# A change to a kernel

A Trainium2 kernel in Tile. Each change is traced through the code before it is run; then its result is given, and at the end why.

## The inputs

From the reference program:

~~~python
D_MODEL = 1024
BATCH = 1
SEQ = 1024
DEPTH = 1
DEC_BATCH = 8
DEC_SEQ = 1
PAST_LEN = 4096
PAGE_SIZE = 128
GDN_HEADS = 8
GDN_DK = 128
GDN_DV = 128
GDN_CONV = 4
GDN_CHUNK = 64
GDN_QK = GDN_HEADS * GDN_DK
GDN_V = GDN_HEADS * GDN_DV
GDN_CONV_CH = 2 * GDN_QK + GDN_V
SWA_Q_HEADS = 16
SWA_KV_HEADS = 4
SWA_GROUP = SWA_Q_HEADS // SWA_KV_HEADS
SWA_HD = 64
SWA_Q = SWA_Q_HEADS * SWA_HD
SWA_KV = SWA_KV_HEADS * SWA_HD
WINDOW = 128
D_FF = 2816
FFN_CONV = 3
IN_WIDTHS = (GDN_CONV_CH, GDN_V, GDN_HEADS, GDN_HEADS, SWA_Q, SWA_KV, SWA_KV, D_MODEL, D_MODEL)
IN_WIDTH = GDN_CONV_CH + GDN_V + 2 * GDN_HEADS + SWA_Q + 2 * SWA_KV + 2 * D_MODEL
EPS = 1e-6
kernel_name = "hybrid_gdn_swa_convffn_adaln_step"
_drawn_inputs = setup_inputs
def setup_inputs(seed: int = 0) -> dict:
    key = jax.random.key(seed)
    ks = jax.random.split(key, 32)
    f32 = jnp.float32
    D = D_MODEL
    def nrm(k, shape, s=1.0):
        return jax.random.normal(k, shape, f32) * s
    dt = jnp.exp(jax.random.uniform(ks[12], (DEPTH, GDN_HEADS), f32, math.log(1e-3), math.log(1e-1)))
    return {
        'x_prompt': nrm(ks[0], (BATCH, SEQ, D)),
        'x_sample': nrm(ks[1], (DEC_BATCH, DEC_SEQ, D)),
        'c_prompt': nrm(ks[2], (BATCH, D)),
        'c_sample': nrm(ks[3], (DEC_BATCH, D)),
        'state_gdn_S': nrm(ks[4], (DEPTH, DEC_BATCH, GDN_HEADS, GDN_DK, GDN_DV), 0.1),
        'state_gdn_conv': nrm(ks[5], (DEPTH, DEC_BATCH, GDN_CONV - 1, GDN_CONV_CH)),
        'cache_swa_k': nrm(ks[6], (DEPTH, DEC_BATCH, WINDOW, SWA_KV_HEADS, SWA_HD)),
        'cache_swa_v': nrm(ks[7], (DEPTH, DEC_BATCH, WINDOW, SWA_KV_HEADS, SWA_HD)),
        'state_ffn_conv': nrm(ks[8], (DEPTH, DEC_BATCH, FFN_CONV - 1, D_FF)),
        'w_mod': nrm(ks[9], (DEPTH, D, 6 * D), 0.5 * D ** -0.5),
        'b_mod': nrm(ks[10], (DEPTH, 6 * D), 0.02),
        'norm1_w': 1.0 + nrm(ks[11], (DEPTH, D), 0.05),
        'norm2_w': 1.0 + nrm(ks[13], (DEPTH, D), 0.05),
        'w_in': nrm(ks[14], (DEPTH, D, IN_WIDTH), D ** -0.5),
        'gdn_conv_w': nrm(ks[15], (DEPTH, GDN_CONV, GDN_CONV_CH), GDN_CONV ** -0.5),
        'gdn_a_log': jnp.log(jax.random.uniform(ks[16], (DEPTH, GDN_HEADS), f32, 1.0, 16.0)),
        'gdn_dt_bias': dt + jnp.log(-jnp.expm1(-dt)),
        'gdn_onorm_w': 1.0 + nrm(ks[17], (DEPTH, GDN_DV), 0.05),
        'w_gdn_out': nrm(ks[18], (DEPTH, GDN_V, D), GDN_V ** -0.5),
        'swa_sinks': nrm(ks[19], (DEPTH, SWA_Q_HEADS)),
        'w_swa_out': nrm(ks[20], (DEPTH, SWA_Q, D), SWA_Q ** -0.5),
        'w_o': nrm(ks[21], (DEPTH, D, D), D ** -0.5),
        'w_ffn_gate': nrm(ks[22], (DEPTH, D, D_FF), D ** -0.5),
        'w_ffn_up': nrm(ks[23], (DEPTH, D, D_FF), D ** -0.5),
        'ffn_conv_w': nrm(ks[24], (DEPTH, FFN_CONV, D_FF), FFN_CONV ** -0.5),
        'ffn_conv_b': nrm(ks[25], (DEPTH, D_FF), 0.02),
        'w_ffn_down': nrm(ks[26], (DEPTH, D_FF, D), D_FF ** -0.5),
        'final_norm_w': 1.0 + nrm(ks[27], (D,), 0.05),
    }
def setup_inputs(seed=0):
    import zlib
    import numpy as np
    out = dict(_drawn_inputs(seed))
    spreads = {}
    factors = {'gdn_onorm_w': 8.0, 'swa_sinks': 8.0, 'ffn_conv_b': 8.0}
    for name, (base, spread) in spreads.items():
        noise = np.random.default_rng([zlib.crc32(name.encode()), seed]).standard_normal(out[name].shape)
        drawn = base * np.exp(spread * noise) if base else spread * noise
        out[name] = __import__('jax').numpy.asarray(drawn.astype(out[name].dtype))
    for name, factor in factors.items():
        out[name] = (out[name] * factor).astype(out[name].dtype)
    return out
~~~

## The kernel

This version passes the check below. Parts that the changes do not touch are left out, as marked.

~~~python
from contextlib import ExitStack, nullcontext
from itertools import chain, islice
import concourse.bass as bass
import concourse.tile as tile
from concourse import mybir
from concourse.masks import make_identity
from concourse._compat import with_exitstack
F32 = mybir.dt.float32
F32R = mybir.dt.float32r
U32 = mybir.dt.uint32
AF = mybir.ActivationFunctionType
ALU = mybir.AluOpType
AX = mybir.AxisListType
PSUM = bass.MemoryType.PSUM
DRAM = bass.MemoryType.DRAM
P = 128
NP = 1024
NS = 8
NT = NP + NS
KC = 8
H = 8
NCH = 8
FT = 22
CONV_W = 3072
EPS = 1e-6
NEG = -1e30
PARTS = [(0, 384), (384, 384), (768, 264)]
QUARTERS = [(0, 256), (256, 256), (512, 260), (772, 260)]
HALF = [(0, 512), (512, 520)]
QW = 260
KEPT = {"ident", "ones", "mhalf", "phalf", "vecs", "fcw", "mT", "a2"}
COL_GATE, COL_BETA, COL_SQ = 3072, 4096, 4112
COL_SK, COL_SV, COL_GA, COL_GB = 5136, 5392, 5648, 6672
def bc(ap, dim, n):
    a = ap.unsqueeze(dim)
    shape = list(a.shape)
    shape[dim] = n
    return a.broadcast_to(shape)
def carver(*rooms):
    used = [0] * len(rooms)
    def small(*shape, r=0):
        n = 1
        for x in shape:
            n *= x
        v = rooms[r][:, used[r]:used[r] + n]
        used[r] += n
        letters = "abcd"[:len(shape)]
        return v.rearrange(f"p ({' '.join(letters)}) -> p {' '.join(letters)}", **dict(zip(letters, shape)))
    return small
class Step:
# ... lines 51 to 61 left out
        self.n, self.bufs = 0, {}
# ... lines 63 to 65 left out
    def pool(self, name, bufs, space=None, ctx=None, side=None):
        kw = {} if space is None else {"space": space}
        if side:
            kw["side"] = side
        if space != DRAM:
            kw["reuse_waits"] = "tile"
        return (ctx or self.ctx).enter_context(self.tc.tile_pool(name=name, bufs=bufs, **kw))
    def t(self, pool, shape, tag, dt=F32, bufs=None):
        self.n += 1
        bufs = self.bufs.setdefault((id(pool), tag), bufs)
        kw = {} if bufs is None else {"bufs": bufs}
        return pool.tile(shape, dt, tag=tag, name=f"{tag}_{self.n}", **kw)
    def const(self, shape, name, dt=F32):
        pool = self.cp if name in KEPT else self.cp2
        return pool.tile(shape, dt, tag=name, name=name)
# ... lines 81 to 101 left out
    def power(self, out, in_, expo):
        e = expo[:in_.shape[0], :]
        self.nc.gpsimd.tensor_tensor(out, in_, e.broadcast_to(list(in_.shape)), op=ALU.pow)
    def split(self, hi, lo, x, eng=None):
        self.nc.scalar.activation(hi, x, AF.Copy)
        (eng or self.nc.vector).tensor_tensor(lo, x, hi.bitcast(F32), op=ALU.subtract)
    def load_split(self, pool, shape, src, tags, bufs, raws, home=None):
        raw = self.t(pool, shape, "raw", bufs=raws)
        self.w_load = self.nc.sync.dma_start(raw, src)
        hi, lo = (self.t(home or pool, shape, tag, F32R, bufs=None if home else bufs) for tag in tags)
        self.split(hi, lo, raw, self.lo_engine)
        return hi, lo
    def load_w(self, src, width=P, where=None, tags=("wh", "wl"), home=None):
        pool, bufs, raws = where or self.where
        return self.load_split(pool, [P, KC, width], src.rearrange("(k p) c -> p k c", p=P), tags, bufs, raws, home)
    def win(self, col, width=P, where=None, **kw):
        return self.load_w(self.I["w_in"][0][:, col:col + width], width, where, **kw)
    def project(self, *args, **kw):
        for _ in self.project_steps(*args, **kw):
            pass
# ... lines 122 to 134 left out
    def spaced(self):
        if not self.steps:
            return nullcontext()
        self.at += 1
        i = min(self.at // self.every, len(self.steps))
        return self.tc.issue_after(self.steps[i - 1]) if i else nullcontext()
    def next_mm(self):
        self.turn = (self.turn + 1) % len(self.mm)
        return self.mm[self.turn]
    def mm3(self, ps, whi, wlo, xhi, xlo, first, last, **kw):
        mm = self.nc.tensor.matmul
        mm(ps, whi, xhi, start=first, stop=False, **kw)
        mm(ps, whi, xlo, start=False, stop=False, **kw)
        self.last_mm = mm(ps, wlo, xhi, start=False, stop=last, **kw).ins
    def new_parts(self):
        return [(self.t(self.b1, [P, KC, n], f"b1h{t}", F32R), self.t(self.b1, [P, KC, n], f"b1l{t}", F32R))
                for t, (_, n) in enumerate(PARTS)]
    def transpose(self, out, in_):
        p = in_.shape[0]
        self.nc.tensor.transpose(out, in_, self.ident[:p, :p])
# ... lines 155 to 200 left out
    def late_modulation(self):
        for lo in range(16, 48, 4):
            pool, tags, rtag = self.mod_where
            self.modulation(pool, self.pmf, "mm", lo, tags, rtag)
            yield
# ... lines 206 to 224 left out
    def norm_scale(self, name, sc, w):
        a = self.const([P, KC, 9], name)
        self.nc.vector.scalar_tensor_tensor(a, self.mT[:, sc:sc + 8, :], 1.0, bc(w, 2, 9), op0=ALU.add, op1=ALU.mult)
        return a
    def token_load(self, pool, src, p, tag):
        x = self.t(pool, [P, NP], tag, bufs={"qst": 8, "raw": 2}.get(tag))
        self.x_load = self.nc.sync.dma_start(x[:p, :], src)
        return x, p
    def token_norm(self, pool, x, p):
        nc, sq = self.nc, self.junk
        ss = self.t(pool, [P, 2], "ss", bufs=3)
        nc.scalar.activation(sq[:p, :], x[:p, :], AF.Square, accum_out=ss[:p, 0:1])
        nc.vector.tensor_scalar(ss[:p, 0:1], ss[:p, 0:1], 1.0 / NP, EPS, op0=ALU.mult, op1=ALU.add)
        self.power(ss[:p, 1:2], ss[:p, 0:1], self.mhalf)
        nc.vector.tensor_scalar_mul(x[:p, :], x[:p, :], ss[:p, 1:2])
        return x
    def load_rows(self, pool, t, tags):
        lo, n = PARTS[t]
        xs = [self.token_load(pool, self.I["x_prompt"][0][lo + c:lo + c + P, :], P, tag)
              for c, tag in zip(range(0, n // P * P, P), tags)]
        if n % P:
            xs.append(self.token_load(pool, self.I["x_sample"].rearrange("b s d -> (b s) d"), NS, tags[-1]))
        return xs
    def norm_part(self, pool, xs):
        return [self.token_norm(pool, x, p) for x, p in xs]
# ... lines 250 to 275 left out
        pool_, bufs, raws = self.where
# ... lines 277 to 357 left out
    def attention(self, pool, psum):
# ... lines 359 to 367 left out
        V = self.t(pool, [P, NCH, 256], "V", bufs=1)
# ... lines 369 to 411 left out
    def first_head(self, pool):
        self.kqv0 = self.t(self.dr, [3, P, NP], "kqv0")
        for i, (tile_, tag) in enumerate(((8, "wmh"), (0, "wml"), (16, "vch"))):
            out = self.t(pool, [P, NCH, P], tag)
            self.conv_tile(pool, tile_, out, "raw")
            self.nc.sync.dma_start(self.kqv0[i], out.rearrange("p n i -> p (n i)"))
            yield
    def attention_values(self, pool, psum, i, V, vx):
        w = self.win(COL_SV + i * P)
        out, end = self.value_pair(pool, psum, i, V, vx)
        self.project(w, self.h, out)
        end()
# ... lines 424 to 426 left out
        def v_out(t, ps):
            nc.scalar.copy(vch[:, PARTS[t][0]:PARTS[t][0] + PARTS[t][1]], ps)
        def v_end():
            nc.gpsimd.tensor_copy(vx[:, i, :], vch[:, NP:])
            for c0 in (0, 4):
                tp = self.t(psum, [P, 4, P], "pt")
                for c in range(4):
                    self.transpose(tp[:, c, :], vch[:, (c0 + c) * P:(c0 + c + 1) * P])
                nc.vector.tensor_copy(V[:, c0:c0 + 4, i * P:(i + 1) * P], tp)
        return v_out, v_end
    def key_pair(self, pool, i, kx):
        nc = self.nc
        KH = [self.t(pool, [P, NP], "kh", F32R, bufs=2) for _ in range(2)]
        KL = [self.t(pool, [P, NP], "kl", F32R, bufs=2) for _ in range(2)]
# ... lines 441 to 454 left out
    def attention_keys(self, pool, i, kx):
        keys, k_out = self.key_pair(pool, i, kx)
        self.project(self.win(COL_SK + i * P), self.h, k_out)
        return keys
# ... lines 459 to 461 left out
        def q_out(t, ps):
            lo, n = PARTS[t]
            np_ = min(n, NP - lo)
            for r in range(2):
                a, b = slice(r * 64, r * 64 + 64), slice(64 - r * 64, 128 - r * 64)
                hi = Qp[r][a, lo:lo + np_]
                nc.scalar.activation(hi, ps[a, :np_], AF.Copy, scale=0.125)
                nc.vector.scalar_tensor_tensor(Qp[r][b, lo:lo + np_], ps[a, :np_], 0.125, hi.bitcast(F32),
                                               op0=ALU.mult, op1=ALU.subtract)
            if t == 2:
                nc.vector.tensor_scalar_mul(self.qs[:, qt, :], ps[:, 256:264], 0.125)
        return Qp, q_out
    def attention_queries(self, pool, *tiles):
        Q = []
        for qt in tiles:
            Qp, q_out = self.query_pair(pool, qt)
            Q += Qp
            self.project(self.win(COL_SQ + qt * P), self.h, q_out)
        return Q
# ... lines 481 to 505 left out
    def attention_block(self, pool, psum, g, n, Q, KH, KL, V, sink, ob):
        nc = self.nc
        E = self.t(pool, [P, 4, P], "E", bufs=3)
# ... lines 509 to 673 left out
    def delta_project(self, pa, pool, h):
        K = self.t(pool, [P, NCH, P], "K", bufs=3)
        Q = self.t(pool, [P, NCH, P], "Q", bufs=3)
        V = self.t(pool, [P, NCH, P], "v0", bufs=1)
        for i, (tile_, out) in enumerate(((8 + h, K), (h, Q), (16 + h, V))):
            if h:
                self.conv_tile(pa, tile_, out)
            else:
                self.nc.sync.dma_start(out.rearrange("p n i -> p (n i)"), self.kqv0[i])
            yield
        self.kqv[h] = K, Q, V
    def head_projections(self, pa, pool, h):
        if h + 2 < H:
            yield from self.delta_gate(pa, pool, h)
            yield from self.delta_project(pa, pool, h + 2)
        else:
            yield from self.pieces(24 if h + 1 == H else 12)
    def pieces(self, n):
        for _ in range(n):
            for _ in range(8):
                next(self.filler, None)
            yield
# ... lines 696 to 698 left out
        def load(c):
            x = self.t(pool, [P, NP], "raw")
            w = min(P, NT - c)
            src = I["x_prompt"][0][c:c + P, :] if w == P else I["x_sample"].rearrange("b s d -> (b s) d")
            nc.sync.dma_start(x[:w], src)
            return x
# ... lines 705 to 719 left out
    def delta_gate(self, pa, pool, h):
        nc = self.nc
        sg = self.t(pool, [P, NT], "sg", bufs=1)
        def gate_out(t, ps):
            lo, n = PARTS[t]
            th = self.t(pa, [P, 512], "th", bufs=2)[:, :n]
            nc.scalar.activation(th, ps, AF.Tanh, scale=0.5)
            nc.vector.scalar_tensor_tensor(sg[:, lo:lo + n], th, 1.0, ps, op0=ALU.add, op1=ALU.mult)
        self.project(self.win(COL_GATE + h * P), self.h, gate_out)
        nc.gpsimd.tensor_copy(self.sgs[:, h, :], sg[:, NP:NT])
        self.sg = sg
        yield
    def delta_prepare(self, pool, psum, h):
        nc = self.nc
        K, Q, V = self.kqv[h]
        G = self.t(pool, [P, NCH, P], "G", bufs=1)
# ... lines 736 to 743 left out
        for a, src in ((0, K), (1, Q)):
# ... lines 745 to 762 left out
        A = self.t(pool, [P, NCH, P], "A", bufs=2)
        U = G
# ... lines 765 to 786 left out
    def delta_scan(self, pool, psum, h, prep):
# ... lines 788 to 790 left out
        S = None
        self.steps, self.at, self.every = [], 0, 2
        def step(ins):
            if h + 2 >= H:
                self.steps.append(ins.ins)
        so = self.t(pool, [P, NCH], "so", bufs=2)
        f = self.t(pool, [P, NCH], "f", bufs=2)
        for n in range(NCH):
# ... lines 799 to 822 left out
            S = S2
# ... lines 824 to 845 left out
    def unit_inverse(self, pool, psum, h, U):
# ... lines 847 to 852 left out
        MR = self.t(pool, [P, 16, 16], "MR", bufs=1)
# ... lines 854 to 857 left out
        T = self.t(pool, [P, 8, 16], "T", bufs=1)
# ... lines 859 to 861 left out
        UZ = self.t(pool, [P, NCH, 64], "UZ", bufs=1)
# ... lines 863 to 881 left out
        TT = self.t(pool, [P, 2, NCH, 32], "MR", bufs=1)
# ... lines 883 to 942 left out
    def last_rows(self, pa):
        nc = self.nc
        for c0 in range(0, 24, 4):
            tp = self.t(self.pmm, [11, 4, P], "mm")
            for c in range(4):
                self.transpose(tp[:, c, :], self.zl[:, c0 + c, :])
            zr = self.t(pa, [11, 4 * P], "th")
            nc.scalar.copy(zr, tp.rearrange("r c i -> r (c i)"))
            nc.sync.dma_start(self.O[4][0, 0][:, c0 * P:(c0 + 4) * P], zr[0:3, :])
            nc.sync.dma_start(self.O[5][0][:, 2, c0 * P:(c0 + 4) * P], zr[3:11, :])
            yield
# ... lines 954 to 1045 left out
    def rows_rsqrt(self, small, ps, n, scale, eps):
        nc = self.nc
        r = small(2, r=1)
        nc.vector.tensor_scalar(r[:n, 0:1], ps, scale, eps, op0=ALU.mult, op1=ALU.add)
        self.power(r[:n, 1:2], r[:n, 0:1], self.mhalf)
        dg = small(P, r=1)
        nc.vector.tensor_scalar_mul(dg[:n, :n], self.ident[:n, :n], r[:n, 1:2])
        return dg, n
    def rows_spread(self, dg, n):
        out = self.t(self.psm, [P, n], "mm")
        self.nc.tensor.matmul(out, self.ones[:n, :], dg[:n, :n], start=True, stop=True)
        return out
    def load_part(self, pool, src, t):
        lo, n = PARTS[t]
        hi = self.t(pool, [P, KC, n], f"b2h{t}", F32R, bufs=1)
        lw = self.t(pool, [P, KC, n], f"b2l{t}", F32R, bufs=1)
        raw = lw.bitcast(F32)
        for k in range(0, KC, 2):
            self.nc.sync.dma_start(raw[:, k:k + 2], src[k:k + 2, :, lo:lo + n].rearrange("k p n -> p k n"))
            self.split(hi[:, k:k + 2], lw[:, k:k + 2], raw[:, k:k + 2])
        return hi, lw
    def sigmoid(self, out, ps, th):
        self.nc.scalar.activation(th, ps, AF.Tanh, scale=0.5)
        self.nc.vector.tensor_scalar(out, th, 0.5, 0.5, op0=ALU.mult, op1=ALU.add)
# ... lines 1070 to 1082 left out
    def later(self, f, by=1000000):
        p = self.tc.cur_priority
        self.tc.cur_priority = p + by
        r = f()
        self.tc.cur_priority -= by
        return r
    def gates(self):
# ... lines 1090 to 1094 left out
        for i, (col, dst) in enumerate(tiles):
            w, ahead = ahead or load(i), None
            def out(t, ps):
                lo, n = PARTS[t]
                s = self.t(self.gt[0], [P, 384], self.gt[1], bufs={"gt": 2, "sgx": 3}.get(self.gt[1]))[:, :n]
                nc.scalar.activation(s, ps, AF.Tanh, scale=0.5)
                nc.gpsimd.tensor_scalar(s, s, 0.5, 0.5, op0=ALU.mult, op1=ALU.add)
                nc.sync.dma_start(dst[:, lo:lo + n], s)
            for t in range(3):
                for step in self.project_steps(w, self.h, out, (t,), self.fill_psum):
                    if self.ahead and ahead is None and i < 15:
                        ahead = load(i + 1)
                    yield
    def branches(self, pool, pool2):
        nc, I = self.nc, self.I
        ob = [self.load_part(pool2, self.ob, t) for t in range(3)]
        ub = [self.t(pool, [P, KC, n], f"t{t}", bufs=1) for t, (_, n) in enumerate(PARTS)]
        self.fill_where, self.gt, self.ahead, self.fill_psum = [self.where], (pool, "sgx"), True, None
# ... lines 1113 to 1116 left out
        def yb_out(t, ps):
            nc.vector.tensor_tensor(ub[t][:, j, :], ps, gate(self.sgb, j, t), op=ALU.mult)
        def ya_out(t, ps):
            u, v = ub[t][:, j, :], gate(self.sga, j, t)
            nc.vector.tensor_tensor(v, ps, v, op=ALU.mult)
            nc.vector.tensor_tensor(u, u, v, op=ALU.add)
            r0, n = PARTS[t]
            for q, (lo, m) in enumerate(QUARTERS):
                c, e = max(lo, r0), min(lo + m, r0 + n)
                if c < e:
                    self.split(*(x[:, j, c - lo:e - lo] for x in self.mix[q]), u[:, c - r0:e - r0])
# ... lines 1128 to 1138 left out
        for t in range(3):
            for j in (6, 7):
                self.project(w[j - 6], ob, yb_out, (t,))
            oa[t] = self.load_part(pool2, self.oa, t)
        self.bctx.close()
        self.bm = self.pool("bm", 1, side="right")
        self.mix = [tuple(self.t(self.bm, [P, KC, QW], f"bm{x}{q}", F32R)[:, :, :n] for x in "hl")
                    for q, (_, n) in enumerate(QUARTERS)]
        for j0 in (0, 2, 4, 6):
# ... lines 1148 to 1155 left out
    def gate_part(self, pool, src, t):
        s = self.t(pool, [P, 384], "sgx", bufs=3)[:, :PARTS[t][1]]
        self.nc.sync.dma_start(s, src)
        return s
    def pair_tiles(self, p):
        tags = ("bmh2", "bml2", "pk2", "pk3", "pk4", "pk5", "bmh3") if p else \
            ("bmh0", "bml0", "bmh1", "bml1", "pk6", "pk0", "pk1")
        return [self.room(tag, [P, KC, QW]) for tag in tags]
    def room(self, tag, shape):
        pool = self.bm if tag[0] == "b" else self.pk if int(tag[2]) < 4 else self.pk2
        return self.t(pool, shape, tag, F32R)
    def output_pass(self, pool, q):
        nc = self.nc
        lo, n = QUARTERS[q]
        x1 = self.x1[q // 2][:, :, lo - HALF[q // 2][0]:][:, :, :n]
        def add(t, ps):
            self.add_gated(t, ps, j, 16)
            sq = self.t(pool, [P, QW], "nsq" if j else "nss", bufs=2)[:, :n]
            if q == 3 and j > 4:
                nc.vector.tensor_tensor(sq, x1[:, j, :], x1[:, j, :], op=ALU.mult)
            else:
                nc.scalar.activation(sq, x1[:, j, :], AF.Square)
            if j == 0:
                self.squares[q] = [sq]
# ... lines 1180 to 1184 left out
        for j in range(8):
            if q == 0:
                self.wo.append(self.output_weights(j))
            nc.sync.dma_start(x1[:, j, :], self.xT[j][:, lo:lo + n])
            if q or j:
                self.project(self.wo[j], self.mix, add, parts=(q,), cols=QUARTERS)
            else:
# ... lines 1192 to 1196 left out
                add(0, ps)
            nc.sync.dma_start(self.x1d[j][:, lo:lo + n], x1[:, j, :])
            yield
    def output_weights(self, j):
        src = self.I["w_o"][0][:, j * P:(j + 1) * P]
# ... lines 1202 to 1205 left out
        else:
            room = self.room(("pk0", "", "pk1", "pk2", "pk3", "pk4", "pk5")[j - 1], [P, KC * QW])
            w = room[:, :NP], room[:, NP:2 * NP]
        for c in (0, 512) if j == 0 else (slice(None),):
# ... lines 1210 to 1212 left out
    def x1_cols(self, j, c, n):
        if len(self.x1) == 2:
            return self.x1[c // 512][:, j, c % 512:c % 512 + n]
        return self.x1[j][:, c:c + n]
    def add_gated(self, t, ps, j, m):
        nc = self.nc
        lo, n = QUARTERS[t]
        np_ = min(n, NP - lo)
        x = self.x1_cols(j, lo, n)
        nc.vector.scalar_tensor_tensor(x[:, :np_], ps[:, :np_], self.mT[:, m + j, 8:9], x[:, :np_],
                                       op0=ALU.mult, op1=ALU.add)
        if np_ < n:
            tmp = self.t(self.cp, [P, NS], "gtmp", bufs=2)
            nc.vector.tensor_tensor(tmp, ps[:, np_:n], self.mT[:, m + j, 0:8], op=ALU.mult)
            nc.vector.tensor_tensor(x[:, np_:n], x[:, np_:n], tmp, op=ALU.add)
    def second_norm(self, pool, psum, t):
# ... lines 1229 to 1232 left out
        p = t // 2
        x = self.x1[p][:, :, lo - HALF[p][0]:][:, :, :n]
        nc_ = (n + P - 1) // P
        rs = self.t(pool, [P, 4], "rs", bufs=2)
# ... lines 1237 to 1267 left out
    def operands(self, pool, p, stage):
        n = QUARTERS[2 * p][1]
        x1 = self.x1[p]
        a1, a2, b1, b2 = (x1[:, k:k + 4, c:c + n] for c in (0, n) for k in (0, 4))
        if stage == 0:
            self.X[p] = [(t[:, 0:4, :n], t[:, 4:8, :n]) for t in self.pair_tiles(p)]
        ops = self.X[p]
        if stage == 0:
# ... lines 1276 to 1279 left out
            return
        d = self.t(pool, [P, 4, QW], "td", bufs=1)[:, :, :n]
        minus = lambda out, x, y: self.nc.vector.tensor_tensor(out, x, y, op=ALU.subtract)
        minus(a1, b1, a1)
# ... lines 1284 to 1299 left out
        src = I["state_ffn_conv"][0].rearrange("b j c -> (b j) c")
# ... lines 1301 to 1318 left out
    def pair_weights(self, pool, w, f, eng=None):
        raw = []
        for k in (0, 512):
            raw.append(self.t(self.pw, [P, 4, 2 * P], "raw", bufs=3))
            self.nc.sync.dma_start(raw[-1], w[k:k + 512, f * P:(f + 2) * P].rearrange("(k p) c -> p k c", p=P))
        (a0, a1), (b0, b1) = ((r[:, :, :P], r[:, :, P:]) for r in raw)
        n = [0]
        def calc(x, y, op):
            s = self.t(self.pw, [P, 4, P], "ws", bufs=3)
            (eng or self.nc.gpsimd).tensor_tensor(s, x, y, op=op)
            return s
        def put(x):
            t = self.t(self.pw if n[0] < 4 else pool, [P, 2, 4, P], f"w{n[0]}", F32R, bufs=1)
            n[0] += 1
            self.split(t[:, 0], t[:, 1], x)
            return t[:, 0], t[:, 1]
        out = [put(a0), put(b0)]
        s1 = calc(a1, b1, ALU.add)
        s2 = calc(s1, a0, ALU.subtract)
        out += [put(s2), put(s1)]
        s3 = calc(a0, a1, ALU.subtract)
        s4 = calc(b0, s2, ALU.subtract)
        return out + [put(s3), put(b1), put(s4)]
    def pair_product(self, psum, w, pairs, evac, after={}):
        nc = self.nc
        bank = lambda pl, tag, n: self.t(pl, [P, 512], tag, bufs=2)[:, :n]
        width = [QUARTERS[2 * p][1] for p in range(2)]
        x, v, y, r = {}, {}, {}, {}
        def product(ps, p, i, first=True):
            (wh, wl), (xh, xl) = w[i], self.X[p][i]
            kw = {} if first else {"skip_group_check": True}
            with self.tc.issue_after(after[i].ins) if i in after else nullcontext():
                for k in range(4):
                    self.mm3(ps, wh[:, k, :], wl[:, k, :], xh[:, k, :], xl[:, k, :], first and k == 0, k == 3, **kw)
        def keep(p, i):
            self.turn = (self.turn + 1) % KC
            r[p, i] = self.copies[:, self.turn, :width[p]]
            nc.scalar.copy(r[p, i], x[p])
        for p in pairs:
            x[p] = bank(self.pmm, "mm", width[p])
            product(x[p], p, 0)
            keep(p, 0)
        for p in pairs:
            y[p] = bank(psum, "wy", width[p])
            product(y[p], p, 1)
            evac(p, 0, 0, y[p], r[p, 0])
        for p in pairs:
            product(x[p], p, 2, False)
            keep(p, 1)
        for p in pairs:
            v[p] = bank(psum, "wv", width[p])
            product(v[p], p, 3)
        for p in pairs:
            product(x[p], p, 4, False)
            keep(p, 2)
            evac(p, 1, 1, v[p], r[p, 2])
        for p in pairs:
            product(x[p], p, 5, False)
            evac(p, 1, 0, x[p], None)
        for p in pairs:
            product(v[p], p, 6, False)
            evac(p, 0, 1, v[p], r[p, 1])
    def ffn_gate_up(self, pool, pool2, psum, f, w, first):
        nc, I = self.nc, self.I
        fcw = self.fcw
        z = [self.t(pool, [P, NT + 2], "fz", bufs=2) for _ in range(2)]
        for i in range(2):
            nc.gpsimd.memset(z[i][:, 0:2], 0.0)
        a = [self.act_tile(pool2) for _ in range(2)]
        done = {}
        def gate(p, i, q, ps, r):
            lo, n = QUARTERS[2 * p + q]
            zq = z[i][:, 2 + lo:2 + lo + n]
            if r is None:
                nc.scalar.copy(zq, ps)
            else:
                nc.vector.tensor_tensor(zq, ps, r, op=ALU.add)
            done[p, i] = done.get((p, i), 0) + 1
            if done[p, i] == 2:
                conv(p, i)
        def conv(p, i):
            c, n = HALF[p]
            e = min(c + n, NP)
            zi, ai = z[i], a[i]
            col = lambda j: fcw[:, j, f + i:f + i + 1]
            nc.vector.tensor_scalar(ai[:, c:e], zi[:, 2 + c:2 + e], col(2), col(3), op0=ALU.mult, op1=ALU.add)
            for j in (0, 1):
                nc.vector.scalar_tensor_tensor(ai[:, c:e], zi[:, j + c:j + e], col(j), ai[:, c:e],
                                               op0=ALU.mult, op1=ALU.add)
            if p:
                nc.gpsimd.tensor_copy(self.fzl[:, f + i, :], zi[:, NP:NP + 10])
                nc.vector.scalar_tensor_tensor(ai[:, NP:], zi[:, 2 + NP:], col(2), self.fsp[:, f + i, :],
                                               op0=ALU.mult, op1=ALU.add)
            th = zi[:, c:c + n]
            nc.scalar.activation(th, ai[:, c:c + n], AF.Tanh)
            nc.vector.scalar_tensor_tensor(ai[:, c:c + n], th, 1.0, ai[:, c:c + n], op0=ALU.add, op1=ALU.mult)
        self.down_weights(f // 2, 0)
        if first:
            ss, r = self.norm_at
            self.pair_product(psum, w, (0,), gate, {2: ss, 4: r})
        self.pair_product(psum, w, (1,) if first else (0, 1), gate)
        w = self.pair_weights(pool, I["w_ffn_up"][0], f, nc.vector if first else None)
        def up(p, i, q, ps, r):
            lo, n = QUARTERS[2 * p + q]
            aq = a[i][:, lo:lo + n]
            if r is not None:
                nc.vector.tensor_tensor(r, ps, r, op=ALU.add)
                ps = r
            nc.vector.tensor_tensor(aq, aq, ps, op=ALU.mult)
            done[p, i] += 1
            if done[p, 0] == done[p, 1] == 4:
                self.act_operands(p, f // 2, a)
        self.down_weights(f // 2, 256)
        self.pair_product(psum, w, (0, 1), up)
    def act_operands(self, p, g, a):
        nc = self.nc
        c, n = HALF[p][0], QUARTERS[2 * p][1]
        (a1, b1), (a2, b2) = ((x[:, c:c + n], x[:, c + n:c + 2 * n]) for x in a)
        x2, x3, x4, x5 = (self.temps[:, i * QW:i * QW + n] for i in range(4))
        minus = lambda out, x, y: nc.gpsimd.tensor_tensor(out, x, y, op=ALU.subtract)
        minus(x3, b1, a1)
        minus(x2, b2, x3)
        minus(x4, b2, b1)
        minus(x5, a2, x2)
        dst = lambda i: self.xd[i, g][:, c // 2:c // 2 + n]
        for i, x in ((0, a1), (1, a2), (6, b2)):
            nc.sync.dma_start(dst(i), x)
        nc.gpsimd.dma_start(self.xd[2:6, g, :, c // 2:c // 2 + n].rearrange("i p n -> p i n"),
                          self.temps[:, :4 * QW].rearrange("p (i n) -> p i n", i=4)[:, :, :n])
    def down_weights(self, g, c):
        nc = self.nc
        w = self.temps[:, 4 * QW:4 * QW + NP].rearrange("p (r h c) -> p r h c", r=2, h=2)
        (a0, a1), (b0, b1) = ([w[:, r, h] for h in range(2)] for r in range(2))
        for r in range(2):
            src = self.I["w_ffn_down"][0][(2 * g + r) * P:(2 * g + r + 1) * P, :]
            nc.sync.dma_start(w[:, r], src.rearrange("p (h c) -> p h c", h=2)[:, :, c:c + 256])
        for out, x, y, op in ((b1, a1, b1, ALU.add), (a1, a0, a1, ALU.subtract), (a0, b1, a0, ALU.subtract),
                              (b0, b0, a0, ALU.subtract)):
            nc.gpsimd.tensor_tensor(out, x, y, op=op)
        for r in range(2):
            nc.gpsimd.dma_start(self.wd2[r, :, g, :, c:c + 256].rearrange("h p c -> p h c"), w[:, r])
    def act_tile(self, pool):
        return self.t(pool, [P, NT], "fa", bufs=2)
    def ffn_down(self, pool, psum):
        nc, I = self.nc, self.I
        G = FT // 2
        tags = ("bmh0", "bmh2", "bml0", "bml2", "bmh1", "pk2", "bml1", "pk3", "pk6", "pk4", "pk0", "pk5", "pk1", "bmh3",
                "bml3")
        order = (0, 2, 4, 5, 3, 6, 1)
        home = {0: (0, 0), 2: (0, 1), 4: (1, 1), 5: (1, 0), 3: (1, 1), 6: (0, 1), 1: (0, 0)}
        plain, mixed = {0: (0, 0), 1: (1, 0), 5: (1, 1)}, {2: (0, 0), 4: (0, 1), 6: (1, 0), 3: (1, 1)}
        steps = [(i, g) for i in order for g in range(G)]
        n = 2 * QW - 4
        ready = {}
        def fetch(s):
            i, g = steps[s]
            raw = self.t(self.pw, [P, n + 512], "raw", bufs=3) if s % 5 < 3 else self.t(pool, [P, n + 512], "dr", bufs=2)
            if i in plain:
                r, h = plain[i]
                src = I["w_ffn_down"][0][(2 * g + r) * P:(2 * g + r + 1) * P, 512 * h:512 * h + 512]
            else:
                r, h = mixed[i]
                src = self.wd2[r, h, g]
            nc.sync.dma_start(raw[:, n:], src)
            nc.sync.dma_start(raw[:, :n], self.xd[i, g])
            room = self.room(tags[s % 15], [P, KC * QW])
            hi, lo = room[:, :n + 512], room[:, n + 512:2 * (n + 512)]
            self.split(hi, lo, raw)
            ready[s] = hi, lo
            if s == 2:
                for j in (2, 3, 4, 5, 6, 7):
                    nc.scalar.dma_start(self.x1[j], self.x1d[j])
        def step(s, ps, p, j, first, last):
            hi, lo = ready[s]
            x, w = slice(256 * p, 256 * p + 256 + 4 * p), slice(n + j * P, n + j * P + P)
            kw = {"skip_group_check": True} if steps[s][0] in (2, 4, 5, 6) else {}
            self.mm3(ps, hi[:, w], lo[:, w], hi[:, x], lo[:, x], first, last, **kw)
        def banks():
            tiles = [(self.pmm, "mm"), (psum, "wv"), (psum, "wy"), (self.pmm, "mm"), (psum, "wv"), (psum, "wy"),
                     (self.pmf, "mm"), (psum, "nr")]
            return {(p, j): self.t(*pt_, bufs=1 if k > 5 else 2) for k, ((p, j), pt_) in
                    enumerate(((pj, (pl, [P, 512], tag)) for pj, (pl, tag) in
                               zip(((p, j) for j in range(4) for p in range(2)), tiles)))}
        def take(ps, i, p, j):
            d, q = home[i]
            t = 2 * p + q
            self.add_gated(t, ps[:, :QUARTERS[t][1]], j + 4 * d, 40)
        ahead, done = 14, 0
        for s in range(len(steps) - G):
            i, g = steps[s]
            while done < min(s + ahead, len(steps)):
                fetch(done)
                done += 1
            if g == 0 and i in (0, 3):
                b = banks()
            for (p, j), ps in b.items():
                step(s, ps[:, :256 + 4 * p], p, j, g == 0 and i in (0, 3), g == G - 1)
                if g == G - 1:
                    take(ps, i, p, j)
        while done < len(steps):
            fetch(done)
            done += 1
        self.ffn_rows(pool, psum)
        tail = self.norm_rows(pool, psum, [0, P])
        chunks = [2 * P, 3 * P, 7 * P, NP, 4 * P, 5 * P, 6 * P]
        for k, (p, j) in enumerate((p, j) for p in (1, 0) for j in range(4)):
            ps = self.t(*((self.pmm, [P, 512], "mm"), (self.pmf, [P, 512], "mm"))[k % 3 == 2], bufs=1 if k % 3 == 2 else 2)
            for g in range(G):
                step(len(steps) - G + g, ps[:, :256 + 4 * p], p, j, g == 0, g == G - 1)
            take(ps, 1, p, j)
            for c in chunks[k:k + 1] if k < 4 else chunks[4:] if k == 4 else ():
                for _ in self.norm_rows(pool, psum, [c]):
                    pass
            for _ in range({5: 6, 6: 1}.get(k, 0)):
                next(tail)
        for _ in tail:
            pass
    def ffn_rows(self, pool, psum):
        nc = self.nc
        for c0 in range(0, FT, 4):
            m = min(4, FT - c0)
            tp = self.t(psum, [10, 4, P], "wv", bufs=2)
            for c in range(m):
                self.transpose(tp[:, c, :], self.fzl[:, c0 + c, :])
            zr = self.t(self.pw, [10, 4 * P], "ws", bufs=3)
            nc.vector.tensor_copy(zr[:, :m * P], tp[:, :m].rearrange("r c i -> r (c i)"))
            nc.sync.dma_start(self.O[10][0, 0][:, c0 * P:(c0 + m) * P], zr[0:2, :m * P])
            nc.sync.dma_start(self.O[11][0][:, 1, c0 * P:(c0 + m) * P], zr[2:10, :m * P])
    def norm_rows(self, pool, psum, chunks):
        nc, I = self.nc, self.I
        if not self.fw:
            self.fw = self.t(pool, [P, NP], "fw", bufs=1)
            nc.sync.dma_start(self.fw, I["final_norm_w"].unsqueeze(0).broadcast_to([P, NP]))
        m, w = len(chunks), min(P, NT - chunks[0])
        ss = self.t(pool, [P, 6, 2], "yss", bufs=2)[:w]
        tiles, ys = [], [self.t(self.pw, [P, NP], "raw", bufs=3)[:w] for _ in chunks]
        squares = {3: (0, 0), 6: (4, 1), 7: (7, 2)} if m > 1 else {3: (0, 0), 7: (4, 1)}
# ... lines 1556 to 1563 left out
                    sq = self.t(self.pw, [P, 4, P], "ws", bufs=3)[:w, :j + 1 - a]
                    nc.scalar.activation(sq, ps[:, a % 4:j % 4 + 1, :], AF.Square, accum_out=ss[:, i, n:n + 1])
            if j == 6 and m > 1:
                nc.vector.tensor_tensor(ss[:, 0, :], ss[:, 0, :], ss[:, 1, :], op=ALU.add)
                nc.vector.tensor_scalar(ss[:, 0, :], ss[:, 0, :], 1.0 / NP, EPS, op0=ALU.mult, op1=ALU.add)
                for ps, y in zip(tiles[0], ys):
                    nc.vector.tensor_tensor(y[:, 512:], ps.rearrange("p k i -> p (k i)"), self.fw[:w, 512:], op=ALU.mult)
            if j < 7:
                yield
        if m > 1:
            nc.vector.scalar_tensor_tensor(ss[:, 3, :], ss[:, 2, :], 1.0 / NP, ss[:, 0, :], op0=ALU.mult, op1=ALU.add)
        else:
            nc.vector.tensor_tensor(ss[:, 2, :1], ss[:, 0, :1], ss[:, 1, :1], op=ALU.add)
            nc.vector.tensor_scalar(ss[:, 3, :1], ss[:, 2, :1], 1.0 / NP, EPS, op0=ALU.mult, op1=ALU.add)
        self.power(ss[:, 4, :m], ss[:, 3, :m], self.mhalf)
        for n, (c, y) in enumerate(zip(chunks, ys)):
            r = ss[:, 4, n:n + 1]
            dst = self.O[0][0][c:c + P, :] if c < NP else self.O[1].rearrange("b s d -> (b s) d")
            for q in (0, 1):
                s = slice(512 - 512 * q, 1024 - 512 * q)
                if m > 1 and q == 0:
                    nc.scalar.activation(y[:, s], y[:, s], AF.Copy, scale=r)
                    nc.scalar.dma_start(dst[:, s], y[:, s])
                else:
                    nc.vector.scalar_tensor_tensor(y[:, s], tiles[q][n].rearrange("p k i -> p (k i)"), r,
                                                   self.fw[:w, s], op0=ALU.mult, op1=ALU.mult)
                    if m > 1:
                        nc.sync.dma_start(dst[:, s], y[:, s])
            if m == 1:
                nc.sync.dma_start(dst, y)
        yield
    def second_half(self):
        nc, S = self.nc, ExitStack
        with S() as c:
            self.pk, self.pw, self.pk2 = (self.pool(name, 1, ctx=c) for name in ("pk", "pw", "pk2"))
            self.where = self.pw, 1, 3
            psum = self.pool("q7", 1, PSUM, ctx=c)
            self.fzl = self.t(self.pk, [P, FT, 10], "fzl")
            self.fsp = self.t(self.pk, [P, FT, NS], "fsp")
            self.xd = self.t(self.dr, [7, FT // 2, P, NT // 2], "xd")
            self.wd2 = self.t(self.dr, [2, 2, FT // 2, P, 512], "wd2")
            with S() as right:
                xr = self.pool("xr", 1, ctx=right, side="right")
                with S() as left:
                    xl = self.pool("xl", 1, ctx=left)
                    self.x1 = [self.t(pl, [P, KC, n], "x1") for pl, (_, n) in zip((xl, xr), HALF)]
                    self.x1d = self.t(self.dr, [KC, P, NT], "x1d")
                    self.squares, self.X, self.wo = {}, {}, []
                    norm = lambda q: self.second_norm(xr, psum, q)
                    self.weave((chain(*(self.output_pass(xr, q) for q in range(4))), 0, 1),
                               (self.ffn_states(xr, psum), 300, 30),
                               (chain(norm(0), self.operands(xr, 0, 0)), 250, 10),
                               (chain(norm(1), self.operands(xr, 0, 1)), 490, 20),
                               (chain(norm(2), self.operands(xr, 1, 0)), 730, 120))
                with S() as left:
                    pool = self.pool("pf", 1, ctx=left)
                    w = self.pair_weights(pool, self.I["w_ffn_gate"][0], 0, nc.vector)
                    last, ops = norm(3), self.operands(xr, 1, 1)
                    self.weave((chain(islice(last, 3), islice(ops, 1), last, ops), -100, 1))
                    right.close()
                    xp = self.pool("xj", 1, ctx=c, side="right")
                    xj = [self.t(xp, [P, NT], f"x1_{j}") for j in range(2)]
                    with S() as right2:
                        pool2 = self.pool("pa", 1, ctx=right2, side="right")
                        self.copies = self.t(self.bm, [P, KC, QW], "bml3", F32R).bitcast(F32)
                        self.temps = self.t(pool2, [P, KC * QW], "r")
                        for f in range(0, FT, 2):
                            if f == 2:
                                for j in range(2):
                                    nc.sync.dma_start(xj[j], self.x1d[j])
                            self.ffn_gate_up(pool, pool2, psum, f,
                                             w if f == 0 else self.pair_weights(pool, self.I["w_ffn_gate"][0], f), f == 0)
            pool = self.pool("pd", 1, ctx=c)
            x1 = {j: self.t(pool, [P, NT], f"x1_{j}") for j in (5, 6, 7, 2, 3, 4)}
            self.x1 = xj + [x1[j] for j in range(2, 8)]
            self.fw = None
            self.ffn_down(pool, psum)
    def run(self):
        S, nc = ExitStack, self.nc
        self.constants()
        with S() as ca:
            with S() as c:
                pool, psum = self.pool("p2", 1, ctx=c), self.pool("q2", 1, PSUM, ctx=c)
                for tag, bufs in dict(qst=8, raw=2, kh=2, kl=2, E=3, obt=2, pp=2, pc=2, o=2).items():
                    self.bufs[id(pool), tag] = bufs
                self.conditioning(pool, psum)
                self.vectors(pool, psum)
                self.h = self.new_parts()
                for lo in (8, 12, 0, 4):
                    self.modulation(pool, psum, "sc", lo, (("qst", 8),), "mrows")
                    if lo == 8:
                        self.junk = self.t(pool, [P, NP], "vch", bufs=1)
                        xs = self.norm_part(pool, self.load_rows(pool, 0, ("raw", "raw", "V")))
                    if lo == 12:
                        self.a1 = self.norm_scale("a1", 8, self.n1w)
                        self.early = [self.win(COL_SK)]
                    if lo == 0:
                        self.early.append(self.win(COL_SQ))
                with self.tc.issue_after(self.mod_load.ins):
                    self.xs = {1: self.load_rows(pool, 1, ["qst"] * 3)}
                    self.junk = self.t(pool, [P, NP], "qst", bufs=8)
                    self.early.append(self.win(COL_SV, tags=("wmh", "wml"), home=pool))
                    self.early.append(self.win(COL_SQ + P, tags=("obt", "obt"), home=pool))
                self.xs[2] = self.load_rows(pool, 2, ("raw", "raw", "V"))
                self.modulate_part(pool, psum, 0, xs, self.a1, 0)
                self.attention(pool, psum)
            cg = S()
            pgt = self.pool("pgt", 1, ctx=cg)
            pg = self.pool("pg", 1, ctx=ca)
            self.fill_side = pg, 1, 1
            self.fill_where, self.gt = [self.fill_side], (pgt, "gt")
            with S() as c:
                pa, pool, psum = self.pool("pa", 1, ctx=c), self.pool("p4", 1, ctx=c), self.pool("q4", 1, PSUM, ctx=c)
                self.W = self.t(pool, [P, NCH, P], "W", bufs=1)
                nc.gpsimd.memset(self.W, 0.0)
                self.kqv = {}
                self.weave((self.delta_project(pa, pool, 0), 0, 1))
                self.weave((self.delta_prepare(pool, psum, 0), 0, 1), (self.delta_project(pa, pool, 1), 100, 1))
                for h in range(H):
                    if h + 2 == H:
                        self.fill_where, self.fill_psum = [self.fill_side, self.where], None
                        self.mm = [self.pmm, self.pmm, self.pmf]
                    prep = self.prep
                    streams = [(self.unit_inverse(pool, psum, h, prep[0]), 0, 1),
                               (self.delta_scan(pool, psum, h, prep), 100, 1)]
                    if h + 2 < H:
                        streams[1:1] = [(self.head_projections(pa, pool, h), 500, 100)]
                        streams.append((self.pieces(3), 10000, 100))
                    else:
                        streams[1:1] = [(self.delta_gate(pa, pool, h), 500, 1)]
                        streams.append((self.head_projections(pa, pool, h), 600, 100))
# ... lines 1695 to 1701 left out
        with S() as c:
            pool2, pool = self.pool("p6b", 1, ctx=c), self.pool("p6", 1, ctx=c)
            self.psm, more = self.pool("qs", 2, PSUM, ctx=c), self.pool("qb", 2, PSUM, ctx=c)
            mm, self.mm = self.mm, [self.pmm, self.pmm, self.pmf, more, more]
            self.branches(pool, pool2)
            self.mm = mm
        cg.close()
# ... lines 1709 to 1711 left out
def body(ctx, tc, I, O):
    Step(ctx, tc, I, O).run()
_INS = ['x_prompt', 'x_sample', 'c_prompt', 'c_sample', 'state_gdn_S', 'state_gdn_conv', 'cache_swa_k',
# ... lines 1715 to 1717 left out
_OUTS = [((1, 1024, 1024), 'float32'), ((8, 1, 1024), 'float32'),
# ... lines 1719 to 1723 left out
def kernel(**inputs):
# ... lines 1725 to 1731 left out
    for name in _INS:
        a = _np.ascontiguousarray(inputs[name])
        arrays[f"in_{name}_dram"] = a
        ins[name] = nc.dram_tensor(f"in_{name}_dram", a.shape, _mybir.dt.from_np(a.dtype), kind="ExternalInput").ap()
    for i, (shape, dtype) in enumerate(_OUTS):
        dt = _mybir.dt.from_np(_np.dtype(dtype))
        outs.append(nc.dram_tensor(f"out_{i}_dram", shape, dt, kind="ExternalOutput").ap())
# ... lines 1739 to 1743 left out
~~~

## The check

Each version is built for the chip and then run in the instruction-level simulator with its race detector on. The run must end, and the outputs must be finite and agree with the reference within bounds. A version can fail by a data race, a semaphore race, a deadlock, NaN or inf, wrong values, a read of memory that it has not written, or a refusal by the build. The simulator fills memory that was never written with NaN and refuses most reads of bytes that still belong to an earlier tile. Tile gives a tile its slot at its first write; tiles of one tag take their slots in the order in which the code first writes them, while other ready work may be reordered; a deadlock over slots is found when the kernel is built.

## Change 1, to the kernel above

~~~diff
--- before.py
+++ after.py
@@ -1412,11 +1412,12 @@
             th = zi[:, c:c + n]
             nc.scalar.activation(th, ai[:, c:c + n], AF.Tanh)
             nc.vector.scalar_tensor_tensor(ai[:, c:c + n], th, 1.0, ai[:, c:c + n], op0=ALU.add, op1=ALU.mult)
-        self.down_weights(f // 2, 0)
+        self.down_weights(pool2, f // 2, 0)
         if first:
             ss, r = self.norm_at
             self.pair_product(psum, w, (0,), gate, {2: ss, 4: r})
         self.pair_product(psum, w, (1,) if first else (0, 1), gate)
+        self.down_weights(pool2, f // 2, P)
         w = self.pair_weights(pool, I["w_ffn_up"][0], f, nc.vector if first else None)
         def up(p, i, q, ps, r):
             lo, n = QUARTERS[2 * p + q]
@@ -1428,13 +1429,15 @@
             done[p, i] += 1
             if done[p, 0] == done[p, 1] == 4:
                 self.act_operands(p, f // 2, a)
-        self.down_weights(f // 2, 256)
+        self.down_weights(pool2, f // 2, 2 * P)
         self.pair_product(psum, w, (0, 1), up)
+        self.down_weights(pool2, f // 2, 3 * P)
     def act_operands(self, p, g, a):
         nc = self.nc
         c, n = HALF[p][0], QUARTERS[2 * p][1]
         (a1, b1), (a2, b2) = ((x[:, c:c + n], x[:, c + n:c + 2 * n]) for x in a)
-        x2, x3, x4, x5 = (self.temps[:, i * QW:i * QW + n] for i in range(4))
+        temps = self.temps[:, 4 * p:4 * p + 4, :n]
+        x2, x3, x4, x5 = (temps[:, i] for i in range(4))
         minus = lambda out, x, y: nc.gpsimd.tensor_tensor(out, x, y, op=ALU.subtract)
         minus(x3, b1, a1)
         minus(x2, b2, x3)
@@ -1444,19 +1447,19 @@
         for i, x in ((0, a1), (1, a2), (6, b2)):
             nc.sync.dma_start(dst(i), x)
         nc.gpsimd.dma_start(self.xd[2:6, g, :, c // 2:c // 2 + n].rearrange("i p n -> p i n"),
-                          self.temps[:, :4 * QW].rearrange("p (i n) -> p i n", i=4)[:, :, :n])
-    def down_weights(self, g, c):
-        nc = self.nc
-        w = self.temps[:, 4 * QW:4 * QW + NP].rearrange("p (r h c) -> p r h c", r=2, h=2)
+                            temps)
+    def down_weights(self, pool, g, c):
+        nc = self.nc
+        w = self.t(pool, [P, 2, 2, P], "wt", bufs=1)
         (a0, a1), (b0, b1) = ([w[:, r, h] for h in range(2)] for r in range(2))
         for r in range(2):
             src = self.I["w_ffn_down"][0][(2 * g + r) * P:(2 * g + r + 1) * P, :]
-            nc.sync.dma_start(w[:, r], src.rearrange("p (h c) -> p h c", h=2)[:, :, c:c + 256])
+            nc.sync.dma_start(w[:, r], src.rearrange("p (h c) -> p h c", h=2)[:, :, c:c + P])
         for out, x, y, op in ((b1, a1, b1, ALU.add), (a1, a0, a1, ALU.subtract), (a0, b1, a0, ALU.subtract),
                               (b0, b0, a0, ALU.subtract)):
             nc.gpsimd.tensor_tensor(out, x, y, op=op)
         for r in range(2):
-            nc.gpsimd.dma_start(self.wd2[r, :, g, :, c:c + 256].rearrange("h p c -> p h c"), w[:, r])
+            nc.gpsimd.dma_start(self.wd2[r, :, g, :, c:c + P].rearrange("h p c -> p h c"), w[:, r])
     def act_tile(self, pool):
         return self.t(pool, [P, NT], "fa", bufs=2)
     def ffn_down(self, pool, psum):
@@ -1487,7 +1490,7 @@
             ready[s] = hi, lo
             if s == 2:
                 for j in (2, 3, 4, 5, 6, 7):
-                    nc.scalar.dma_start(self.x1[j], self.x1d[j])
+                    nc.gpsimd.dma_start(self.x1[j], self.x1d[j])
         def step(s, ps, p, j, first, last):
             hi, lo = ready[s]
             x, w = slice(256 * p, 256 * p + 256 + 4 * p), slice(n + j * P, n + j * P + P)
@@ -1626,7 +1629,7 @@
                     with S() as right2:
                         pool2 = self.pool("pa", 1, ctx=right2, side="right")
                         self.copies = self.t(self.bm, [P, KC, QW], "bml3", F32R).bitcast(F32)
-                        self.temps = self.t(pool2, [P, KC * QW], "r")
+                        self.temps = self.t(pool2, [P, KC, QW], "r")
                         for f in range(0, FT, 2):
                             if f == 2:
                                 for j in range(2):
~~~

### Trace

1. Hunks in order.
 - `ffn_gate_up`: `down_weights` now takes `pool2` and is called four times per `f`, with column starts 0, 128, 256 and 384, in place of two (0 and 256).
 - `act_operands`: the scratch moves from columns of a flat `self.temps` to `self.temps[:, 4 * p:4 * p + 4, :n]`; the SWDGE store takes that view.
 - `down_weights`: the scratch becomes a tile of tag `wt`, `[P, 2, 2, P]`, bufs=1, in pool `pa`; load, arithmetic and store ranges shrink from 256 to 128 columns.
 - `ffn_down`: the six `x1` reloads move from `nc.scalar` to `nc.gpsimd`.
 - `second_half`: `self.temps` goes from `[P, KC * QW]` to `[P, KC, QW]`, still tag `r`.

2. Are all columns of `wd2` still written?
 `wd2` is `[2, 2, 11, P, 512]`. For g=0 the stores cover `c:c+P` = 0:128, 128:256, 256:384 and 384:512, for r=0 and 1, and both h through `wd2[r, :, g, :, c:c + P]`. g=5 (f=10) and g=10 (f=20) go the same way. `fetch` reads `self.wd2[r, h, g]`, all 512 columns, so every byte it reads has a writer. With one range missing, NaN would have arrived here; none is missing.

3. Shapes in `down_weights`.
 `src` is `[128, 1024]`, viewed as `[128, 2, 512]` and cut to `[128, 2, 128]`. `w[:, r]` is `[128, 2, 128]`. The store destination, `[h, p, c]` rearranged to `p h c`, is `[128, 2, 128]`. Partitions stay on dim 0 on the SBUF side. Each `w[:, r, h]` is `[128, 128]` fp32 in SBUF, legal for GpSimd. Row pieces are 512 bytes, and no dtype is cast.

4. Does the narrower step change values?
 The in-place sequence is b1 = a1+b1, a1 = a0-a1, a0 = b1-a0, b0 = b0-a0. Each operation is elementwise in the column index, so cutting 256 columns into two runs of 128 gives the same numbers. The order of the four operations is untouched. The `mixed` table, which names slots (0,0), (0,1), (1,0) and (1,1), still finds the same content.

5. One slot for `wt`: does a later load overwrite data not yet stored?
 The second call's first write is `nc.sync.dma_start(w[:, r], ...)` at r=0. It needs the slot, held by the first call's tile until its last accessors, the two `nc.gpsimd.dma_start(self.wd2[...], w[:, r])`, have finished. Tile derives that release from all accessors, with a semaphore on DMA completion. This is needed: the Trainium skill's DMA page states that DMAs are not ordered by queue and that the completion semaphore is the order a kernel has. The wait is Tile's, so the overwrite cannot come early.

6. Can that slot close a cycle?
 Every accessor of one `wt` tile lies inside one call: two loads, four GpSimd operations and two stores. None depends on a later `wt` tile, nor on `raw`, `ws`, `fa` or PSUM. For f=0 the sequence is tile 1 (c=0), matmuls, tile 2 (c=128), `pair_weights`, tile 3, matmuls, tile 4; f=2 starts tile 5. Releasing tile k needs only its own instructions, already traced. The tag order is the code order. No cycle forms.

7. The `temps` views.
 For p=0, planes 0..3 and n = `QUARTERS[0][1]` = 256; for p=1, planes 4..7 and n = 260. The shape has KC = 8 planes of QW = 260, so plane 7, column 259 is the last element and in bounds. `temps[:, i]` is `[128, n]`, matching `x[:, c:c + n]`: 0:256 and 256:512 for p=0, 512:772 and 772:1032 for p=1, inside NT = 1032.

8. Does the store read unwritten scratch?
 At p=0 the view stops at column 256, so columns 256..259 are never read. x2, x3, x4 and x5 are planes 0, 1, 2 and 3; all four `minus` calls write them, and x2 reads x3 only after it is written. The destination `xd[2:6, g, :, c // 2:c // 2 + n]` spans 0:256 or 256:516 in a row of 516. It becomes `[p, i, n]` = `[128, 4, n]`, equal to `temps`. The i order is the same as before, so `xd` indices 2..5 keep their meaning.

9. What the old layout ordered.
 Formerly both p shared planes 0..3, and the weights sat at columns 1040..2063 of the same tile. Now p=0, p=1 and the weights have disjoint bytes. The remaining reuse is the next f's write over this f's store source of the same p, same tile and same bytes, which Tile's access history orders. The separate regions remove orderings that no data needs.

10. Space.
 `wt` adds 2*2*128*4 = 2048 bytes per partition. In this phase `pa` holds `fa` 2*4128 = 8256, `r` 8320 and `wt` 2048, so 18624; `xj` adds 8256 and `pf` (w4..w6) 12288: 39168 on top of `pk`, `pw`, `pk2` and `bm`. The earlier phase of the passing code has `xl` 8*512*4 = 16384 and `xr` with at least 8*520*4 = 16640, `nsq` 2080, `nss` 2080 and `td` 4160: 41344 on the same pools, all open together. The new peak stays 2176 bytes below one that already fits. The full total includes tags in left-out lines, but the comparison does not need them.

11. The `x1` reload on the GpSimd queue.
 `x1[j]` is `[P, NT]` fp32 in SBUF and `x1d[j]` is `[P, NT]` fp32 in DRAM: a plain copy, which SWDGE may do. Writers of `x1d` are the `output_pass` stores, tracked on the DRAM tile. Could GpSimd block itself on that? The memory's last GpSimd accessors, in `act_operands` at f=20, are traced before it, and a slot is granted only after its release is scheduled. The queue change costs time at most.

12. Other users of `self.temps` or `down_weights`.
 The printed uses are the changed ones, and the four calls all pass `pool2`. Left-out lines of `norm_rows`, `second_norm` and `operands` are not judged. `self.t` accepts `bufs=1`, as its printed signature shows.

13. Weighing.
 The riskiest new access is the load into the single `wt` slot while the preceding SWDGE stores may still read it; the slot release over all accessors closes it. Coverage of `wd2`, the bounds of `temps` and the space were counted and hold. No fault is met on any schedule that the printed lines allow, so the forecast is that the version passes.

Verdict before the run: it passes the check (chance of passing: 91 in 100).

### Result

The version passed the check.

## Why change 1 passed

A near version was refused by the build:

~~~text
ValueError: Not enough space for pool "pf" with 22.125 kb per partition, max_allocated=0 in MemoryType.SB. There was 20.34375 kb per partition left
  Pool allocated at kernel.py:72
  line 1743, in kernel: body(tc, ins, outs)
~~~

From that version to this one:

~~~diff
--- before.py
+++ after.py
@@ -1413,10 +1413,10 @@
             nc.scalar.activation(th, ai[:, c:c + n], AF.Tanh)
             nc.vector.scalar_tensor_tensor(ai[:, c:c + n], th, 1.0, ai[:, c:c + n], op0=ALU.add, op1=ALU.mult)
-        self.down_weights(pool, f // 2, 0)
+        self.down_weights(pool2, f // 2, 0)
         if first:
             ss, r = self.norm_at
             self.pair_product(psum, w, (0,), gate, {2: ss, 4: r})
         self.pair_product(psum, w, (1,) if first else (0, 1), gate)
-        self.down_weights(pool, f // 2, P)
+        self.down_weights(pool2, f // 2, P)
         w = self.pair_weights(pool, I["w_ffn_up"][0], f, nc.vector if first else None)
         def up(p, i, q, ps, r):
@@ -1430,7 +1430,7 @@
             if done[p, 0] == done[p, 1] == 4:
                 self.act_operands(p, f // 2, a)
-        self.down_weights(pool, f // 2, 2 * P)
+        self.down_weights(pool2, f // 2, 2 * P)
         self.pair_product(psum, w, (0, 1), up)
-        self.down_weights(pool, f // 2, 3 * P)
+        self.down_weights(pool2, f // 2, 3 * P)
     def act_operands(self, p, g, a):
         nc = self.nc
~~~

The tight place is SBUF space beside pool `pf`. The new tile `w = self.t(pool, [P, 2, 2, P], "wt", bufs=1)` costs 2*2*128*4 = 2048 bytes per partition. The four calls pass `pool2`, so it lies in `pa`, opened after `right.close()` has freed `xr`.

The near version passed `pool`, so `wt` was counted in `pf`. Its printed tags are `w4` to `w6`, 3*4096 = 12288 bytes, and two `fz` tiles of 4136, padded to 4160: 8320. That is 20608 bytes, 20.125 KiB; with `wt` it is 22656, exactly the message's 22.125 kb. Only 20.34375 kb (20832 bytes) was left. Without `wt`, `pf` fits with 224 bytes to spare. The message does not name the neighbour; likely it is `xr`, still open when `pf` is created.

The deciding rule, from the message, is that a pool's whole size must fit where it is opened. The build accepted `pa` with `wt`.

Reuse of the one `wt` slot is kept right by the slot release over all accessors, the two `wd2` stores included. `temps = self.temps[:, 4 * p:4 * p + 4, :n]` keeps the halves apart, planes 0 to 3 and 4 to 7. The chip was not run.

The trace in hindsight. The forecast was right. Steps 2, 5, 6, 7 and 8 hold and carry the data argument; space, the tight risk, was closed by a wrong count.

Step 10 is false: "`pf` (w4..w6) 12288" omits `fz`; `pf` is 20608. The phase total is 47488, not 39168, so "stays 2176 bytes below" 41344 fails: it is 6144 above that partial sum. That sum also leaves out padding: a `nsq` or `nss` tile of 1040 bytes takes 1056, so each tag takes 2112, not 2080. Step 13 repeats the error where it says that the space was "counted" and holds.

Step 11 is false in "last GpSimd accessors, in `act_operands` at f=20": `self.down_weights(pool2, f // 2, 3 * P)` is traced after them.

Step 12 left the unprinted lines open; step 11's grant rule was asserted. The result settles that the space fits and that the build finds no slot cycle.

To carry over. When a change adds a tile to a pool, count every tag of that pool, here `fz` beside `w4` to `w6`, with padding, and check it against what is open when that pool is created.
